# A change to a kernel

A Trainium2 kernel in raw Bass. Each change is traced through the code before it is run; then its result is given, and at the end why.

## The inputs

From the reference program:

~~~python
D_MODEL = 1024
BATCH = 1
SEQ = 256
DEPTH = 2
CHUNK = 64
EPS = 1e-6
ROPE_BASE = 10000.0
RET_HEADS = 4
RET_DIM = 128
RET_VDIM = 128
ATT_HEADS = 8
ATT_DIM = 64
ATT_LEFT_CHUNKS = 8
REL_CLIP = 128
REL_SIZE = CHUNK - 1 + REL_CLIP + 1
SB_HEADS = 16
SB_DIM = 64
SB_BLOCK = 128
N_EXPERTS = 16
N_GROUPS = 4
TOP_K = 2
D_EXPERT = 512
N_EVEN = (DEPTH + 1) // 2
N_ODD = DEPTH // 2
RET_W = RET_HEADS * RET_DIM
RET_VW = RET_HEADS * RET_VDIM
ATT_W = ATT_HEADS * ATT_DIM
EVEN_IN = 2 * RET_W + 2 * RET_VW + 3 * ATT_W
EVEN_MIX = RET_VW + ATT_W
EVEN_SPLITS = (RET_W, 2 * RET_W, 2 * RET_W + RET_VW, 2 * RET_W + 2 * RET_VW,
               2 * RET_W + 2 * RET_VW + ATT_W, 2 * RET_W + 2 * RET_VW + 2 * ATT_W)
SB_W = SB_HEADS * SB_DIM
ODD_IN = 3 * SB_W
HEAD_DIM = 64
N_A_LAYERS = DEPTH // 2
N_B_LAYERS = DEPTH - N_A_LAYERS
MEM_LEN = 256
MEM_HEADS = 4
MEM_W = MEM_HEADS * HEAD_DIM
RWKV_HEADS = (D_MODEL - MEM_W) // HEAD_DIM
RWKV_W = RWKV_HEADS * HEAD_DIM
BLOCK = 128
def setup_inputs(seed=0):
    out = dict(first_inputs(seed))
    for name, value in second_inputs(seed + 1).items():
        if name != "x":
            out[name + "_2"] = value
    return out
def setup_inputs(seed=0):
    import zlib
    import numpy as np
    out = dict(_drawn_inputs(seed))
    spreads = {}
    factors = {'att_q_norm_g': 8.0,
     'att_k_norm_g': 3.64,
     'ffn_pre_norm_2': 4.765,
     'mix_norm_2': 3.517,
     'ffn_post_norm_2': 5.769,
     'mem_norm_2': 8.0,
     'mem_q_norm_2': 8.0,
     'mem_k_norm_2': 8.0,
     'a_w_up_2': 5.368,
     'a_a0_2': 3.176,
     'a_kk_scale_2': 64.0,
     'a_k_a_2': 6.016,
     'a_lnx_g_2': 52.633,
     'a_lnx_b_2': 64.0,
     'b_q_norm_2': 8.0,
     'kv_norm_2': 22.355,
     'kv_k_norm_2': 21.697,
     'rel_bias_2': 17.36}
    for name, (base, spread) in spreads.items():
        noise = np.random.default_rng([zlib.crc32(name.encode()), seed]).standard_normal(out[name].shape)
        drawn = base * np.exp(spread * noise) if base else spread * noise
        out[name] = __import__('jax').numpy.asarray(drawn.astype(out[name].dtype))
    for name, factor in factors.items():
        out[name] = (out[name] * factor).astype(out[name].dtype)
    return out
~~~

## The kernel

This version passes the check below. Parts that the changes do not touch are left out, as marked.

~~~python
from contextlib import ExitStack
import math
import numpy as np
import concourse.bass as bass
from concourse import mybir
F32 = mybir.dt.float32
F32R = mybir.dt.float32r
BF16 = mybir.dt.bfloat16
U32 = mybir.dt.uint32
ALU = mybir.AluOpType
ACT = mybir.ActivationFunctionType
AX = mybir.AxisListType
P = 128
T = 256
NT = T // P
D = 1024
KD = D // P
# ... lines 18 to 20 left out
RAW = 3
PIECE = 2048
# ... lines 23 to 83 left out
class Plan:
    def __init__(self):
        self.pieces = []
        self.held = [None] * RAW
        self.loads = [0] * RAW
        self.slot = 0
        self.ada_order = []
# ... lines 91 to 97 stand in the diff
        self.pieces.append(dict(kind=kind, what=what, slot=s, after=[self.held[s]], landed=16 * self.loads[s]))
        self.held[s] = free
        self.slot = (s + 1) % RAW
    def rwkv(self):
        self.pieces.append(dict(kind="rwkv", what=0, slot=0, after=[self.held[0], self.held[1]], landed=0))
        self.held[0] = self.held[1] = ("rwkv_over", 1)
        self.slot = 2
    def ada(self, row, third):
# ... lines 106 to 127 stand in the diff
        order.append(("down", n - 1))
        for kind, c in order:
            self.split += 1
            self.add(kind, (name, c), ("w_lo", self.split))
        self.swi_chunks += n
def plan():
# ... lines 134 to 149 left out
    p.swiglu("pre1", FFN_CHUNKS)
    p.gemm("mem1", 512)
    p.gemm("b_q", D)
    p.gemm("b_out", D, 512)
    p.swiglu("post1", FFN_CHUNKS)
# ... lines 155 to 160 stand in the diff
         "n_mem1", "n_mix1", "n_post1"]
JOB_BASE = {"att": 0, "mem0": 16, "mem1": 24, "dil": 32}
def build(nc, a, out):
    ctx = ExitStack()
    with ctx:
# ... lines 166 to 168 left out
        def sem(name):
            if name not in sems:
                sems[name] = ctx.enter_context(nc.semaphore(name))
            return sems[name]
        scratch_bias = nc.dram_tensor("bias_rows", [20, 512], F32, kind="Internal").ap()
        ring = sb("ring", [P, RAW * PIECE])
        w_hi = sb("w_hi", [P, RAW, PIECE], F32R)
        w_lo = sb("w_lo", [P, RAW, PIECE], F32R)
        h_hi = sb("h_hi", [P, KD, T], F32R)
        h_lo = sb("h_lo", [P, KD, T], F32R)
# ... lines 179 to 195 left out
        def bank(b, n=1):
            return psum[:, b, :] if n == 1 else psum[:, b:b + n, :].rearrange("p b n -> p (b n)")
# ... lines 198 to 207 left out
        for nm, w in (("ident", 128), ("ones", 128), ("neg_from", 128), ("neg_ones", 128), ("chunk_incl", 128),
                      ("head_ones", 128), ("head_cols", 2), ("lower", 16)):
# ... lines 210 to 212 left out
        hT = view(HT, KD, T)
# ... lines 214 to 217 left out
        def piece(n):
            s = PL.pieces[n]["slot"]
            return ring[:, s * PIECE:(s + 1) * PIECE]
# ... lines 221 to 243 left out
        NSHIFT = {"n_even": mcols[:, 0, 0, :], "n_moe0": mcols[:, 0, 2, :], "n_odd": mcols[:, 1, 0, :],
# ... lines 245 to 334 left out
        JOBS = {"att": [("att", h, t) for h in range(8) for t in range(NT)],
# ... lines 336 to 338 left out
        def gemm_dst(name, c):
            lo = 512 * c
# ... lines 341 to 380 left out
        def _(sp):
# ... lines 382 to 391 left out
            def load(n, src, k):
                s = PL.pieces[n]["slot"]
                sp.dma_start(piece(n).rearrange("p (k n) -> p k n", k=k), src).then_inc(sem(f"landed{s}"), 16)
            def static_piece(n):
                pc = PL.pieces[n]
# ... lines 397 to 424 left out
            def ada_half(t, h, before):
                src = ada_1[:, t, h, :]
                sp.wait_ge(sem("ada_used"), ADA_PIECES + before)
                sp.dma_start(ada1, src).then_inc(sem("ada1_landed"), 16)
            def moe(name):
                s = PL.swi[name]
                layer, first = int(name[-1]), s["first"]
# ... lines 432 to 437 left out
                with sp.Fori(0, loops - 1) as i:
                    for q in range(4):
                        r = 2 + 3 * q
                        for j, (kind, e, half) in enumerate((("gate", 2 * i + 2 + (q + 1) // 2, (q + 1) % 2),
# ... lines 442 to 444 left out
                            sp.wait_ge(sem("w_lo"), s["split"] + 12 * i + 12 + r + j - 2)
# ... lines 446 to 472 left out
        def _(pl):
            pl.dma_start(cact[:, :], a["c"].rearrange("a (p t) -> p (a t)", t=KD)).then_inc(sem("c_in"), 16)
            pl.dma_start(x[:, :, :], a["x"].rearrange("a (t p) d -> p (a t) d", p=P)).then_inc(sem("x_in"), 16)
            pl.dma_start(keep[:, :], a["c_keep"]).then_inc(sem("keep_in"), 16)
            pl.dma_start(gcols[:, :, :], a["gain_cols"].rearrange("p (n k) -> p n k", k=KD)).then_inc(sem("cols_in"), 16)
# ... lines 478 to 495 left out
            pl.dma_start(view(WORK, 2176), a["c_even"]).then_inc(sem("even_in"), 16)
# ... lines 497 to 500 left out
            def toeplitz(dst, row, t):
# ... lines 502 to 508 stand in the diff
                    toeplitz(bias_att(h, t), h, t).then_inc(sem("bias_in"), 16)
            pl.dma_start(anti, a["c_anti"]).then_inc(sem("anti_in"), 16)
            pl.wait_ge(sem("bias_in"), 256)
            pl.wait_ge(sem("even_in"), 16)
# ... lines 513 to 523 left out
            pl.wait_ge(sem("norm_T"), 4 * (NORMS.index("n_mix0") + 1))
            pl.wait_ge(sem("heads_ok"), 3)
            pl.dma_start(rw_reset, a["c_reset"]).then_inc(sem("reset_in"), 16)
            pl.wait_ge(sem("x_new"), 7)
# ... lines 528 to 534 stand in the diff
                        toeplitz(bias_dil(g, h, t), 8 + 4 * g + h, t).then_inc(sem("bias2_in"), 16)
# ... lines 536 to 538 left out
        def blocks_tok(src, tiles, dst):
# ... lines 540 to 562 left out
        TR_BASE, n = {}, 0
        for nm, bl in TRS.items():
            TR_BASE[nm] = n
            n += len(bl)
        def tr_counts(nm):
            e = TR_BASE[nm] + len(TRS[nm])
# ... lines 569 to 576 stand in the diff
                for i, (srcs, _) in enumerate(TRS[nm]):
                    B = TR_BASE[nm] + i
                    e = B - 4
                    if e >= 0:
                        pe.wait_ge(sem("tr_act" if e % 2 == 0 else "tr_dve"), e // 2 + 1)
# ... lines 582 to 584 left out
            def transposed(nm):
                na, nd = tr_counts(nm)
                if na > 0:
                    pe.wait_ge(sem("tr_act"), na)
                if nd > 0:
                    pe.wait_ge(sem("tr_dve"), nd)
            def norm(nm):
# ... lines 592 to 600 left out
                pe.wait_ge(sem("norm_act"), 4 * (n + 1))
# ... lines 602 to 607 stand in the diff
                    if G >= 4:
                        for e in EVAC[G - 4]:
                            pe.wait_ge(sem(e[0]), e[1])
# ... lines 611 to 631 stand in the diff
                def zero_products(start):
# ... lines 633 to 635 left out
                        m.then_inc(sem("sums_done"), 1)
# ... lines 637 to 643 stand in the diff
                            pe.matmul(o, wh[:, k, fs], h_hi[:, k, :], start=k == 0, stop=False)
                            pe.matmul(o, wh[:, k, fs], h_lo[:, k, :], start=False, stop=False)
                            m = pe.matmul(o, wl[:, k, fs], h_hi[:, k, :], start=False, stop=k == KD - 1)
                    m.then_inc(sem("w_used"), 1)
# ... lines 648 to 654 stand in the diff
                            ts = slice(P * t, P * t + P)
                            for h in range(2):
                                o, hs = bank(2 * t + h), slice(512 * h, 512 * h + 512)
                                for lhs, rhs in ((hh, wh), (hh, wl), (hl, wh)):
                                    m = pe.matmul(o, lhs[:, f, ts], rhs[:, f, hs], start=False, stop=False,
                                                  skip_group_check=True)
                    m.then_inc(sem("w_used"), 1)
# ... lines 662 to 668 stand in the diff
                with pe.Fori(0, loops) as i:
# ... lines 670 to 680 left out
            def attention(kind, *ready):
                for r in ready:
                    pe.wait_ge(sem(r[0]), r[1])
                jobs, base = JOBS[kind], JOB_BASE[kind]
# ... lines 685 to 742 left out
            pe.wait_ge(sem("ada_used"), KD)
# ... lines 744 to 906 left out
            for g in range(3):
# ... lines 908 to 920 left out
                for l in range(5):
# ... lines 922 to 928 left out
                    for s in range(2):
# ... lines 930 to 932 left out
                        for m4 in range(4):
                            cols = slice(P * m4, P * m4 + P)
# ... lines 935 to 948 left out
            for c in range(4):
# ... lines 950 to 968 left out
                for i in range(6):
                    cols = slice(P * i, P * i + P)
# ... lines 971 to 976 left out
            for i in range(7):
# ... lines 978 to 988 left out
                if i >= 1:
# ... lines 990 to 993 left out
                    pair = slice(P * i1, P * i1 + P)
# ... lines 995 to 1024 left out
        def _(act):
# ... lines 1026 to 1030 left out
            def norm(nm):
# ... lines 1032 to 1047 left out
                for j in (0, 1, 4, 5):
                    b = j // 2
                    act.wait_ge(sem("norm_T"), 4 * n + b + 1)
                    shift = NSHIFT[nm][:, j:j + 1] if nm in NSHIFT else 0.0
                    act.activation(hT[:, j, :], bank(b)[:, T * (j % 2):T * (j % 2) + T], ACT.Identity, bias=shift,
# ... lines 1053 to 1064 stand in the diff
                        act.activation(d, ps[:, 0:d.shape[1]], ACT.Copy).then_inc(sem("ev_act"), 1)
                    elif kind == "feat":
                        act.activation(flat(dst[:, 0:2, :]), ps, ACT.Copy,
                                       scale=0.125 if c < 2 else 1.0).then_inc(sem("ev_act"), 1)
                    elif kind == "kv":
# ... lines 1070 to 1076 stand in the diff
                                act.wait_ge(sem("shift_mixed"), n - 3)
# ... lines 1078 to 1083 stand in the diff
                    if B % 2 == 0:
                        act.wait_ge(sem("tr_done"), B + 1)
                        act.activation(dst, bank(4 + B % 4)[:, 0:P * len(srcs)], ACT.Copy).then_inc(sem("tr_act"), 1)
            def heads(n):
# ... lines 1088 to 1109 stand in the diff
                s = PL.swi[nm]
                G0, U0 = s["base"], s["split"]
                def chunk(c, q, n, split):
                    act.wait_ge(sem("w_used"), U0 + n + 1)
                    act.wait_ge(sem("hid_ready"), max(G0 + c, 1) if isinstance(c, int) else G0 + c)
                    act.activation(flat(hid[q % 2]), bank(4 + 2 * (q % 2)), ACT.Silu).then_inc(sem("silu_done"), 1)
# ... lines 1116 to 1121 stand in the diff
                with act.Fori(0, loops) as i:
                    for q in range(4):
                        chunk(4 * i + q + 1, q + 1, 12 * i + 3 * q + 2,
                              lambda j: split_piece(nm, 3 * q + 2 + j, 12 * i + 3 * q + 2 + j, i))
# ... lines 1126 to 1128 left out
            def attention(kind):
                jobs, base = JOBS[kind], JOB_BASE[kind]
                for j in range(len(jobs) + 1):
                    J = base + j
                    if j < len(jobs):
# ... lines 1134 to 1139 left out
                        dst = att_p[:, j % 2, :].rearrange("p (s n) -> p s n", n=T)[:, 0:len(segs), 0:n]
# ... lines 1141 to 1154 left out
            def modulation(layer):
# ... lines 1156 to 1162 stand in the diff
            act.activation(proj_e[:, :, 1536:2048], proj_e[:, :, 1536:2048], ACT.Silu).then_inc(sem("even_gate"), 1)
            modulation(0)
            transposes("ret_qk")
            for h in range(4):
                act.wait_ge(sem("ret_pv"), h + 1)
                act.activation(xn[:, :, P * h:P * h + P], bank(2 + h % 2)[:, 0:T].rearrange("p (t n) -> p t n", t=NT),
                               ACT.Copy).then_inc(sem("ret_moved"), 1)
            heads(0)
# ... lines 1171 to 1191 stand in the diff
                    h = s_
# ... lines 1193 to 1198 left out
                if s_ >= 1:
                    h = s_ - 1
                    act.wait_ge(sem("sb_sums"), h + 1)
# ... lines 1202 to 1222 stand in the diff
            attention("mem0")
# ... lines 1224 to 1250 left out
            for g in range(3):
                for l in range(5):
                    for s in range(2):
# ... lines 1254 to 1257 left out
                        act.activation(flat(t_x[s]), bank(3 * s), ACT.Copy).then_inc(sem("rw_x"), 1)
                    if l == 0:
                        for s in range(2):
# ... lines 1261 to 1263 left out
                            for e in range(2):
                                o = P * i + 64 * e
                                m = act.activation(U[:, :, o:o + 64], src[:, e, :, 64 * e:64 * e + 64], ACT.Copy)
                            m.then_inc(sem("rw_u"), 1)
            for c in range(4):
                t, rows = c // 2, slice(64 * (c % 2), 64 * (c % 2) + 64)
                act.wait_ge(sem("rw_y_ps"), c + 1)
# ... lines 1271 to 1303 stand in the diff
            done = [0]
# ... lines 1305 to 1308 left out
            def norm(nm):
# ... lines 1310 to 1317 left out
                for j in (2, 3, 6, 7):
                    b = j // 2
                    dve.wait_ge(sem("norm_T"), 4 * n + b + 1)
                    if nm in NSHIFT:
                        m = dve.tensor_scalar(hT[:, j, :], bank(b)[:, T * (j % 2):T * (j % 2) + T], NGAIN[nm][:, j:j + 1],
                                              NSHIFT[nm][:, j:j + 1], ALU.mult, ALU.add)
                    else:
                        m = dve.tensor_scalar(hT[:, j, :], bank(b)[:, T * (j % 2):T * (j % 2) + T], NGAIN[nm][:, j:j + 1], None, ALU.mult)
# ... lines 1326 to 1338 stand in the diff
                        d = dst[:, 1, :]
                        dve.tensor_copy(d, ps[:, 0:d.shape[1]]).then_inc(sem("ev_dve"), 1)
                    elif kind == "feat":
                        dve.tensor_scalar(flat(dst[:, 2:4, :]), ps, 0.125 if c < 2 else 1.0, None, ALU.mult)\
                           .then_inc(sem("ev_dve"), 1)
                    elif kind == "kv":
                        for lo, hi, d, o in KV_PARTS[c]:
                            m = dve.tensor_copy(d[:, 1, o:o + hi - lo], ps[:, lo:hi])
                        m.then_inc(sem("ev_dve"), 1)
                    elif kind == "shift":
                        for f in range(4):
                            n = 4 * c + f
                            dve.wait_ge(sem("shift_mu"), n - n % 2 + 2)
                            m = dve.scalar_tensor_tensor(
                                out=F[:, n, :], in0=bank(pair + f // 2)[:, T * (f % 2):T * (f % 2) + T],
                                scalar=omu[:, n:n + 1], in1=sh_tmp[n % 4][:, 0:T], op0=ALU.mult, op1=ALU.add)
                            m.then_inc(sem("shift_mixed"), 1)
                    else:
                        cols = slice(512 * c, 512 * c + 512)
                        both = psum[:, pair:pair + 2, :]
                        if kind == "resid_g":
                            row = grow[dst[0]][0][:, cols].unsqueeze(1)
                            step(dve.tensor_tensor(xn[:, :, cols], both, bc(row, [P, NT, 512]), ALU.mult))
                            m = dve.tensor_tensor(x[:, :, cols], x[:, :, cols], xn[:, :, cols], ALU.add)
                        else:
                            m = dve.tensor_tensor(x[:, :, cols], x[:, :, cols], both, ALU.add)
                        if c == 1:
# ... lines 1366 to 1371 stand in the diff
                    if B % 2 == 1:
                        dve.wait_ge(sem("tr_done"), B + 1)
                        dve.tensor_copy(dst, bank(4 + B % 4)[:, 0:P * len(srcs)]).then_inc(sem("tr_dve"), 1)
            def heads(n, parts, width, gains, scale=1.0):
# ... lines 1376 to 1400 left out
            def attention(kind):
                jobs, base = JOBS[kind], JOB_BASE[kind]
                for j in range(len(jobs) + 2):
# ... lines 1404 to 1414 left out
                    if j >= 2:
# ... lines 1416 to 1418 left out
                        step(dve.reciprocal(erec[:, j % 2:j % 2 + 1], esum[:, (j - 2) % 4:(j - 2) % 4 + 1]))
# ... lines 1420 to 1432 stand in the diff
            def swiglu(nm):
                s = PL.swi[nm]
                G0, U0 = s["base"], s["split"]
# ... lines 1436 to 1438 left out
                def product(c, q, n, e):
                    dve.wait_ge(sem("silu_done"), G0 + c + 2)
                    dve.wait_ge(sem("w_used"), U0 + n + 1)
# ... lines 1442 to 1452 left out
                def ada_part(i, q):
                    dve.wait_ge(sem("ada1_landed"), 32 * i + 16 * q + 16)
                    half = acc[:, q * ADA_HALF:(q + 1) * ADA_HALF]
                    dve.scalar_tensor_tensor(out=half, in0=ada1, scalar=csilu[:, bass.ds(i, 1)], in1=half,
                                             op0=ALU.mult, op1=ALU.add).then_inc(sem("ada_used"), 1)
# ... lines 1458 to 1484 left out
                dve.wait_ge(sem("sums_done"), s["no"] + 1)
# ... lines 1486 to 1504 left out
            def ada_piece(n):
                no, row, third = PL.ada_order[n]
                dve.wait_ge(sem(f"landed{PL.pieces[no]['slot']}"), PL.pieces[no]["landed"])
                if row > 0:
                    dve.wait_ge(sem("ada_used"), n if third == 0 else n - 1)
                dve.scalar_tensor_tensor(out=acc_0[third], in0=piece(no), scalar=csilu[:, row:row + 1], in1=acc_0[third],
                                         op0=ALU.mult, op1=ALU.add).then_inc(sem("ada_used"), 1)
# ... lines 1512 to 1514 left out
            dve.tensor_tensor(view(WORK + 4768, 512)[0:12, :], bank(7)[0:12, :], view(WORK + 2176, 4, 512)[0:12, 3, :],
                              ALU.add).then_inc(sem("bias_rows"), 1)
            dve.wait_ge(sem("cols_in"), 80)
            dve.tensor_scalar(omu[:, :], rcols[:, 0:SHIFT_TILES], -1.0, 1.0, ALU.mult, ALU.add).then_inc(sem("hid_ready"), 1)
            dve.wait_ge(sem("silu_done"), 1)
            dve.wait_ge(sem("ada_b_in"), 48)
            for n in range(KD):
# ... lines 1522 to 1528 stand in the diff
            dve.wait_ge(sem("ev_act"), 7)
            dve.wait_ge(sem("ev_dve"), 7)
            dve.wait_ge(sem("even_in"), 16)
# ... lines 1532 to 1562 left out
            dve.tensor_tensor(xn[:, :, 0:512], xn[:, :, 0:512], proj_e[:, :, 1536:2048], ALU.mult)\
# ... lines 1564 to 1570 stand in the diff
                sel, cmp_, eq = rt[:, 32:64], rt[:, 64:192], rt[:, 192:320]
                rank, pick, gs = rt[:, 320:352], rt[:, 352:384], rt[:, 384:392]
                gpick, tot = rt[:, 392:400], rt[:, 400:402]
                step(dve.tensor_tensor(sel.rearrange("p (t e) -> p t e", t=NT), rt_sc.rearrange("p (t e) -> p t e", t=NT),
                                       bc(router_b[:, :].unsqueeze(1), [P, NT, NE]), ALU.add))
                def ranks(v, groups, out_):
                    n = 16 * groups
                    v3 = v.rearrange("p (g e) -> p g e", e=4)
                    other = bc(v3.unsqueeze(2), [P, groups, 4, 4])
                    own = bc(v3.unsqueeze(3), [P, groups, 4, 4])
# ... lines 1581 to 1604 left out
                for b in range(1, 8, 2):
                    dve.wait_ge(sem("comb_ps"), 8 * layer + b + 1)
# ... lines 1607 to 1619 stand in the diff
                if s_ < 16:
# ... lines 1621 to 1624 left out
                    dve.scalar_tensor_tensor(out=sb_sp[h % 2], in0=bank(h % 2)[:, 0:384], scalar=0.0, in1=sb_abs[h % 2],
                                             op0=ALU.max, op1=ALU.add).then_inc(sem("sb_soft"), 1)
# ... lines 1627 to 1638 left out
                if s_ >= 2:
                    h = s_ - 2
                    dve.wait_ge(sem("sb_pv"), h + 1)
# ... lines 1642 to 1659 stand in the diff
                    dve.wait_ge(sem(e[0]), e[1])
                mk = [mem_kv[:, t, 0:256].rearrange("p (h d) -> p h d", h=4) for t in range(NT)]
                dve.wait_ge(sem("norm_T"), 4 * (NORMS.index(f"n_mem{q}") + 1))
                heads(n, mk, 64, [(0, 4, 4 + q, 1.0)])
# ... lines 1664 to 1670 stand in the diff
            gemm("a_in")
# ... lines 1672 to 1674 left out
            for e in moved("a_in", 5):
                dve.wait_ge(sem(e[0]), e[1])
            mq = [q_mem_a[:, t, :].rearrange("p (h d) -> p h d", h=4) for t in range(NT)]
            dve.wait_ge(sem("norm_T"), 4 * (NORMS.index("n_mix0") + 1))
# ... lines 1679 to 1748 left out
            dve.wait_ge(sem("tr_act"), tr_counts("rw_v")[0])
            dve.wait_ge(sem("tr_act"), tr_counts("rw_k")[0])
# ... lines 1751 to 1767 left out
            for c in range(4):
# ... lines 1769 to 1772 left out
                dve.tensor_tensor(Z, bank(0, 2)[:, 0:768], U[:, t, :], ALU.add).then_inc(sem("rw_z"), 1)
# ... lines 1774 to 1839 left out
            step(dve.tensor_tensor(y_r, y_r, yc, ALU.add))
            dve.wait_ge(sem("rw_gate"), 1)
# ... lines 1842 to 1854 stand in the diff
            dve.wait_ge(sem("norm_T"), 4 * (NORMS.index("n_kv") + 1))
            heads(4, [kd[:, t, :].rearrange("p (h d) -> p h d", h=12) for t in range(NT)], 64, [(0, 12, 7, 1.0)])
            dve.memset(tiny[:, 160:161], 0.0).then_inc(sem("heads_ok"), 1)
# ... lines 1858 to 1869 stand in the diff
            dve.wait_ge(sem("norm_T"), 4 * (NORMS.index("n_mix1") + 1))
            heads(6, [q_d[:, t, :].rearrange("p (h d) -> p h d", h=16) for t in range(NT)], 64,
                  [(0, 12, 6, 0.125), (12, 16, 3, 0.125)])
            dve.memset(tiny[:, 160:161], 0.0).then_inc(sem("heads_ok"), 1)
# ... lines 1874 to 1884 stand in the diff
            "ffn_post_w_out_2", "mem_w_kv_2", "a_w_in_2", "a_w_up_2", "a_a_up_2", "a_g_up_2", "a_w_out_2", "b_w_q_2",
            "b_w_out_2", "kv_w_2", "rel_bias_2", "a_lnx_g_2", "a_lnx_b_2", "router_b"]
def kernel(**inputs):
# ... lines 1888 to 1891 left out
    def cols(v):
# ... lines 1893 to 1913 left out
~~~

## The check

Each version is built for the chip and then run in the instruction-level simulator with its race detector on. The run must end, and the outputs must be finite and agree with the reference within bounds. A version can fail by a data race, a semaphore race, a deadlock, NaN or inf, wrong values, a read of memory that it has not written, or a refusal by the build. The simulator fills memory that was never written with NaN and refuses most reads of bytes that still belong to an earlier tile. The race detector takes semaphore waits and drains, with what follows from them, as order. Queue order serves between TensorE's matmuls and transposes, except in the row-tile case below; on another engine it does not order a compute instruction's write after an earlier compute instruction's read, whatever the distance. It also counts as data races, when nothing orders them, two engines on one PSUM bank and 32-partition quadrant, reads included; two matmuls from different row tiles of one tiling mode into one bank and quadrant; and two Pool instructions in which different Q7 cores both read or both write the same 16 partitions, the cores being counted from each operand's start partition. A wait on an engine's compute instruction covers its earlier compute instructions. Most reads of SBUF or PSUM bytes last written under another tensor's name are refused, padding included.

## Change 1, to the kernel above

~~~diff
--- before.py
+++ after.py
@@ -91,7 +91,7 @@
         self.gemms = {}
         self.done_at = []
         self.swi = {}
-        self.gemm_chunks = self.gemm_pieces = self.swi_chunks = self.split = 0
+        self.gemm_chunks = self.swi_chunks = self.split = 0
     def add(self, kind, what, free):
         s = self.slot
         self.loads[s] += 1
@@ -106,22 +106,24 @@
         self.ada_order.append((len(self.pieces), row, third))
         self.add("ada", ADA_PER_ROW * row + third, ("ada_used", len(self.ada_order)))
     def gemm(self, name, width, cols=256, between=()):
-        g = dict(base=self.gemm_chunks, n=-(-width // 512), width=width, pieces=[], cols=cols)
+        g = dict(base=self.gemm_chunks, n=-(-width // 512), width=width, pieces=[], cols=cols, split=self.split)
         between = list(between)
         for o in range(0, width, cols):
-            self.gemm_pieces += 1
+            self.split += 1
             g["pieces"].append(len(self.pieces))
-            self.add("gemm", (name, o), ("gemm_done", self.gemm_pieces))
+            self.add("gemm", (name, o), ("w_lo", self.split))
             if between:
                 self.ada(*between.pop(0))
             if (o + cols) % 512 == 0 or o + cols >= width:
-                self.done_at.append(self.gemm_pieces)
+                self.done_at.append(self.split)
         for part in between:
             self.ada(*part)
         self.gemm_chunks += g["n"]
         self.gemms[name] = g
     def swiglu(self, name, n):
-        self.swi[name] = dict(base=self.swi_chunks, n=n, first=len(self.pieces), no=len(self.swi), split=self.split)
+        first = len(self.pieces)
+        self.swi[name] = dict(base=self.swi_chunks, n=n, first=first, no=len(self.swi), split=self.split,
+                              pieces=list(range(first, first + 3 * n)))
         order = [("gate", 0), ("up", 0)]
         for c in range(1, n):
             order += [("gate", c), ("up", c), ("down", c - 1)]
@@ -155,6 +157,13 @@
     return p
 PL = plan()
 SWIGLUS = list(PL.swi)
+STAGES = {**PL.gemms, **PL.swi}
+SPLITS = {"n_even": 4, "even_mix": 4, "n_moe0": 4, "n_odd": 4, "odd_mix": 4, "n_moe1": 4, "n_pre0": 4, "n_mem0": 4,
+          "n_mix0": 4, "a_mix": 4, "n_post0": 4, "n_kv": 4, "n_pre1": 4, "n_mem1": 4, "n_mix1": 4, "b_mix": 2,
+          "n_post1": 4}
+SPLIT_BASE = {nm: sum(list(SPLITS.values())[:i]) for i, nm in enumerate(SPLITS)}
+SPLIT_OF = {"even_in": "n_even", "even_out": "even_mix", "odd_in": "n_odd", "odd_out": "odd_mix", "mem0": "n_mem0",
+            "a_in": "n_mix0", "a_out": "a_mix", "kv": "n_kv", "mem1": "n_mem1", "b_q": "n_mix1", "b_out": "b_mix"}
 HT, XN, PROJ, ROWS, WORK = 0, 2048, 4096, 11264, 15360
 POOL = 24576
 NORMS = ["n_even", "n_moe0", "n_odd", "n_moe1", "n_pre0", "n_mem0", "n_mix0", "n_post0", "n_kv", "n_pre1",
@@ -502,7 +511,7 @@
                 n = P * (t + 1)
                 src = bass.AP(tensor=scratch_bias.tensor, offset=row * 512 + 128 - P * t, ap=[[1, P], [1, n]])
                 return pl.dma_start(dst, src)
-            pl.wait_ge(sem("gemm_done"), PL.done_at[PL.gemms["even_in"]["base"] + 6])
+            pl.wait_ge(sem("w_used"), PL.done_at[PL.gemms["even_in"]["base"] + 6])
             pl.wait_ge(sem("mod_rows"), 1)
             for h in range(8):
                 for t in range(NT):
@@ -528,7 +537,7 @@
             pl.dma_start(memx, a["mem_2"].rearrange("a (t p) d -> p (a t) d", p=P)).then_inc(sem("mem_in"), 16)
             pl.wait_ge(sem("x_new"), 8)
             pl.wait_ge(sem("heads_ok"), 5)
-            pl.wait_ge(sem("gemm_done"), PL.done_at[PL.gemms["b_q"]["base"]])
+            pl.wait_ge(sem("w_used"), PL.done_at[PL.gemms["b_q"]["base"]])
             for g in range(3):
                 for h in range(4):
                     for t in range(NT):
@@ -569,8 +578,6 @@
             return (e + 1) // 2, e // 2
         @block.tensor
         def _(pe):
-            def landed(n):
-                pe.wait_ge(sem(f"landed{PL.pieces[n]['slot']}"), PL.pieces[n]["landed"])
             def transposes(nm, *ready):
                 for r in ready:
                     pe.wait_ge(sem(r[0]), r[1])
@@ -602,6 +609,8 @@
                 pe.wait_ge(sem("norm_dve"), 4 * (n + 1))
             def gemm(nm):
                 g = PL.gemms[nm]
+                split = SPLIT_OF[nm]
+                pe.wait_ge(sem("h_split_lo"), SPLIT_BASE[split] + SPLITS[split])
                 for c in range(g["n"]):
                     G = g["base"] + c
                     kind = gemm_dst(nm, c)[0]
@@ -611,21 +620,20 @@
                     pair, cols = 2 * (G % 4), g["cols"]
                     ks = PIECE // cols
                     for o in range(512 * c, min(512 * c + 512, g["width"]), cols):
-                        no = g["pieces"][o // cols]
-                        landed(no)
-                        wt = piece(no).rearrange("p (k n) -> p k n", k=ks)
+                        n = g["split"] + o // cols
+                        pe.wait_ge(sem("w_lo"), n + 1)
+                        wh, wl = (w[:, n % 3, :].rearrange("p (k n) -> p k n", k=ks) for w in (w_hi, w_lo))
                         lo = o - 512 * c
-                        if kind in ("feat", "shift"):
-                            for f in range(2):
-                                dst = bank(pair + lo // 256)[:, T * f:T * f + T]
-                                for k in range(ks):
-                                    m = pe.matmul(dst, wt[:, k, P * f:P * f + P], hT[:, k, :], start=k == 0, stop=k == ks - 1)
-                        else:
-                            for t in range(NT):
-                                for k in range(ks):
-                                    m = pe.matmul(bank(pair + t)[:, lo:lo + cols], hT[:, k, P * t:P * t + P], wt[:, k, :],
-                                                  start=k == 0, stop=k == ks - 1)
-                        m.then_inc(sem("gemm_done"), 1)
+                        for f in range(2):
+                            fs = slice(P * f, P * f + P)
+                            dst = bank(pair + lo // 256)[:, T * f:T * f + T] if kind in ("feat", "shift") else \
+                                bank(pair + f)[:, lo:lo + cols]
+                            for k in range(ks):
+                                for q, (wt, ht) in enumerate(((wh, h_hi), (wh, h_lo), (wl, h_hi))):
+                                    lhs, rhs = (wt[:, k, fs], ht[:, k, :]) if kind in ("feat", "shift") else \
+                                        (ht[:, k, fs], wt[:, k, :])
+                                    m = pe.matmul(dst, lhs, rhs, start=k == 0 and q == 0, stop=k == ks - 1 and q == 2)
+                        m.then_inc(sem("w_used"), 1)
             def swiglu(nm):
                 s = PL.swi[nm]
                 G0, U0 = s["base"], s["split"]
@@ -637,7 +645,7 @@
                 def gate_up(c, q, n, j, r):
                     pe.wait_ge(sem("w_lo"), U0 + n + 1)
                     pe.wait_ge(sem("silu_done" if j == 0 else "hid_ready"), max(G0 + c, 1) if isinstance(c, int) else G0 + c)
-                    wh, wl = (w[:, r, :].rearrange("p (k n) -> p k n", k=KD) for w in (w_hi, w_lo))
+                    wh, wl = (w[:, (U0 + r) % 3, :].rearrange("p (k n) -> p k n", k=KD) for w in (w_hi, w_lo))
                     for f in range(2):
                         for k in range(KD):
                             o, fs = bank(4 + 2 * (q % 2) + j)[:, T * f:T * f + T], slice(P * f, P * f + P)
@@ -648,7 +656,7 @@
                 def down(c, q, n, r):
                     pe.wait_ge(sem("w_lo"), U0 + n + 1)
                     pe.wait_ge(sem("hid_ready"), G0 + c + 2)
-                    wh, wl = (w[:, r, :].rearrange("p (k n) -> p k n", n=D) for w in (w_hi, w_lo))
+                    wh, wl = (w[:, (U0 + r) % 3, :].rearrange("p (k n) -> p k n", n=D) for w in (w_hi, w_lo))
                     hh, hl = hid_hi[:, q % 2], hid_lo[:, q % 2]
                     for f in range(2):
                         for t in range(NT):
@@ -662,7 +670,7 @@
                 if XSEEN["n_" + nm] > 0:
                     pe.wait_ge(sem("x_new"), XSEEN["n_" + nm])
                 zero_products(True)
-                pe.wait_ge(sem("h_split_lo"), 4 * (s["no"] + 1))
+                pe.wait_ge(sem("h_split_lo"), SPLIT_BASE["n_" + nm] + 4)
                 gate_up(0, 0, 0, 0, 0)
                 gate_up(0, 0, 1, 1, 1)
                 loops = (s["n"] - 1) // 4
@@ -1053,12 +1061,16 @@
                                    scale=NGAIN[nm][:, j:j + 1]).then_inc(sem("norm_act"), 1)
             def gemm(nm):
                 g = PL.gemms[nm]
+                count = len(g["pieces"])
+                for k in range(1, min(3, count)):
+                    split_piece(nm, k, k)
                 for c in range(g["n"]):
                     G = g["base"] + c
                     kind, dst = gemm_dst(nm, c)
-                    if kind.startswith("resid"):
-                        continue
-                    act.wait_ge(sem("gemm_done"), PL.done_at[G])
+                    if 2 * c + 3 < count:
+                        split_piece(nm, 2 * c + 3, 2 * c + 3)
+                    if not kind.startswith("resid"):
+                        act.wait_ge(sem("w_used"), PL.done_at[G])
                     ps = bank(2 * (G % 4))
                     if kind == "copy":
                         d = dst[:, 0, :]
@@ -1070,7 +1082,7 @@
                         for lo, hi, d, o in KV_PARTS[c]:
                             m = act.activation(d[:, 0, o:o + hi - lo], ps[:, lo:hi], ACT.Copy)
                         m.then_inc(sem("ev_act"), 1)
-                    else:
+                    elif kind == "shift":
                         for f in range(4):
                             n = 4 * c + f
                             if n > 3:
@@ -1078,6 +1090,8 @@
                             tmp = sh_tmp[n % 4]
                             act.activation(tmp[:, 1:T + 1], bank(2 * (G % 4) + f // 2)[:, T * (f % 2):T * (f % 2) + T],
                                            ACT.Copy, scale=rcols[:, n:n + 1]).then_inc(sem("shift_mu"), 1)
+                    if 2 * c + 4 < count:
+                        split_piece(nm, 2 * c + 4, 2 * c + 4)
             def transposes(nm):
                 for i, (srcs, dst) in enumerate(TRS[nm]):
                     B = TR_BASE[nm] + i
@@ -1088,22 +1102,23 @@
                 act.wait_ge(sem("heads_var"), n + 1)
                 act.activation(hrstd, hvar, ACT.Sqrt).then_inc(sem("heads_rstd"), 1)
             def split_piece(nm, r, n, turn=0):
-                s = PL.swi[nm]
-                pc = PL.pieces[s["first"] + r]
+                s = STAGES[nm]
+                pc = PL.pieces[s["pieces"][r]]
                 act.wait_ge(sem(f"landed{pc['slot']}"), pc["landed"] + 64 * turn)
                 if not isinstance(n, int) or s["split"] + n > 2:
                     act.wait_ge(sem("w_used"), s["split"] + n - 2)
-                act.activation(w_hi[:, r % 3, :], piece(s["first"] + r), ACT.Copy).then_inc(sem("w_split_hi"), 1)
-            def before(nm):
-                split_piece(nm, 0, 0)
-                split_piece(nm, 1, 1)
+                act.activation(w_hi[:, (s["split"] + r) % 3, :], piece(s["pieces"][r]), ACT.Copy)\
+                   .then_inc(sem("w_split_hi"), 1)
             def split_h(nm):
-                n = NORMS.index("n_" + nm)
-                for b in (0, 2, 1, 3):
-                    if b == 0:
-                        act.wait_ge(sem("norm_act"), 4 * (n + 1))
-                    if b == 1:
-                        act.wait_ge(sem("norm_dve"), 4 * (n + 1))
+                if nm.startswith("n_"):
+                    n = NORMS.index(nm)
+                    own, other = [(b, "norm_act", 4 * n + 4) for b in (0, 2)], [(b, "norm_dve", 4 * n + 4) for b in (1, 3)]
+                else:
+                    n = TR_BASE[nm]
+                    own, other = ([(b, ("tr_act", "tr_dve")[(n + b) % 2], (n + b) // 2 + 1)
+                                   for b in range(SPLITS[nm]) if (n + b) % 2 == e] for e in range(2))
+                for b, written, count in own + other:
+                    act.wait_ge(sem(written), count)
                     act.activation(h_hi[:, 2 * b:2 * b + 2, :], hT[:, 2 * b:2 * b + 2, :], ACT.Copy)\
                        .then_inc(sem("h_split_hi"), 1)
             def swiglu(nm):
@@ -1116,6 +1131,7 @@
                     split(3)
                     split(4)
                     split(5)
+                split_piece(nm, 1, 1)
                 split_piece(nm, 2, 2)
                 chunk(0, 0, 0, lambda j: split_piece(nm, j, j) if j < 5 else None)
                 loops = (s["n"] - 1) // 4
@@ -1156,7 +1172,9 @@
                 act.wait_ge(sem("mod_rows"), layer + 1)
                 for j in range(2):
                     act.activation(grow[layer][j], bank(2 * j, 2), ACT.Copy).then_inc(sem("mod_rows_in"), 1)
+            split_piece("even_in", 0, 0)
             norm("n_even")
+            split_h("n_even")
             gemm("even_in")
             act.wait_ge(sem("ev_act"), 7)
             act.wait_ge(sem("ev_dve"), 7)
@@ -1171,21 +1189,25 @@
             heads(1)
             transposes("att_qk")
             attention("att")
+            split_piece("even_out", 0, 0)
             transposes("even_mix")
+            split_h("even_mix")
             def router(layer):
                 act.wait_ge(sem("router_ps"), layer + 1)
                 act.activation(rt_sc, bank(4)[:, 0:2 * NE], ACT.Sigmoid).then_inc(sem("router_sig"), 1)
                 for b in range(0, 8, 2):
                     act.wait_ge(sem("comb_ps"), 8 * layer + b + 1)
                     act.activation(flat(comb_b[:, 2 * b:2 * b + 2, :]), bank(b), ACT.Copy).then_inc(sem("comb_act"), 1)
-            before("moe0")
+            split_piece("moe0", 0, 0)
             norm("n_moe0")
-            split_h("moe0")
+            split_h("n_moe0")
             router(0)
             swiglu("moe0")
             act.wait_ge(sem("x_new"), 2)
             modulation(1)
+            split_piece("odd_in", 0, 0)
             norm("n_odd")
+            split_h("n_odd")
             gemm("odd_in")
             for s_ in range(17):
                 if s_ < 16:
@@ -1202,21 +1224,27 @@
                     if h > 1:
                         act.wait_ge(sem("sb_pv"), h - 1)
                     act.activation(sb_a[h % 2], bank(2 + h % 2)[:, 0:384], ACT.Exp).then_inc(sem("sb_exp"), 1)
+            split_piece("odd_out", 0, 0)
             transposes("odd_mix")
-            before("moe1")
+            split_h("odd_mix")
+            split_piece("moe1", 0, 0)
             norm("n_moe1")
-            split_h("moe1")
+            split_h("n_moe1")
             router(1)
             swiglu("moe1")
-            before("pre0")
+            split_piece("pre0", 0, 0)
             norm("n_pre0")
-            split_h("pre0")
+            split_h("n_pre0")
             swiglu("pre0")
+            split_piece("mem0", 0, 0)
             norm("n_mem0")
+            split_h("n_mem0")
             gemm("mem0")
             heads(2)
             transposes("mem0_k")
+            split_piece("a_in", 0, 0)
             norm("n_mix0")
+            split_h("n_mix0")
             gemm("a_in")
             heads(3)
             transposes("mem0_q")
@@ -1271,33 +1299,43 @@
                 act.activation(y_r[rows, t, :], bank(2, 2)[rows, 0:768], ACT.Copy).then_inc(sem("rw_y"), 1)
             act.wait_ge(sem("rw_yvar"), 1)
             act.activation(hrstd, hvar, ACT.Sqrt).then_inc(sem("rw_yrstd"), 1)
+            split_piece("a_out", 0, 0)
             transposes("a_mix")
-            before("post0")
+            split_h("a_mix")
+            split_piece("post0", 0, 0)
             norm("n_post0")
-            split_h("post0")
+            split_h("n_post0")
             swiglu("post0")
+            split_piece("kv", 0, 0)
             norm("n_kv")
+            split_h("n_kv")
             gemm("kv")
             heads(4)
             transposes("kd")
-            before("pre1")
+            split_piece("pre1", 0, 0)
             norm("n_pre1")
-            split_h("pre1")
+            split_h("n_pre1")
             swiglu("pre1")
+            split_piece("mem1", 0, 0)
             norm("n_mem1")
+            split_h("n_mem1")
             gemm("mem1")
             heads(5)
             transposes("mem1_k")
+            split_piece("b_q", 0, 0)
             norm("n_mix1")
+            split_h("n_mix1")
             gemm("b_q")
             heads(6)
             transposes("dil_q")
             attention("mem1")
             attention("dil")
+            split_piece("b_out", 0, 0)
             transposes("b_mix")
-            before("post1")
+            split_h("b_mix")
+            split_piece("post1", 0, 0)
             norm("n_post1")
-            split_h("post1")
+            split_h("n_post1")
             swiglu("post1")
         @block.vector
         def _(dve):
@@ -1326,13 +1364,15 @@
                     m.then_inc(sem("norm_dve"), 1)
             def gemm(nm):
                 g = PL.gemms[nm]
+                count = len(g["pieces"])
+                for k in range(1, min(3, count)):
+                    split_piece(nm, k, k)
                 for c in range(g["n"]):
                     G = g["base"] + c
                     kind, dst = gemm_dst(nm, c)
-                    if nm == "even_in":
-                        for n in range(KD + 2 * c, KD + 2 * c + 2):
-                            ada_piece(n)
-                    dve.wait_ge(sem("gemm_done"), PL.done_at[G])
+                    if 2 * c + 3 < count:
+                        split_piece(nm, 2 * c + 3, 2 * c + 3)
+                    dve.wait_ge(sem("w_used"), PL.done_at[G])
                     pair = 2 * (G % 4)
                     ps = bank(pair + 1)
                     if kind == "copy":
@@ -1366,6 +1406,8 @@
                             m.then_inc(sem("x_new"), 1)
                         else:
                             m.then_inc(sem("resid_first"), 1)
+                    if 2 * c + 4 < count:
+                        split_piece(nm, 2 * c + 4, 2 * c + 4)
             def transposes(nm):
                 for i, (srcs, dst) in enumerate(TRS[nm]):
                     B = TR_BASE[nm] + i
@@ -1420,13 +1462,20 @@
                         dve.tensor_scalar(o, bank(6 + j % 2)[:, 0:64], erec[:, j % 2:j % 2 + 1], None, ALU.mult)\
                            .then_inc(sem("att_o"), 1)
             def split_piece(nm, r, n):
-                s = PL.swi[nm]
+                s = STAGES[nm]
+                slot = (s["split"] + r) % 3
                 dve.wait_ge(sem("w_split_hi"), s["split"] + n + 1)
-                dve.tensor_tensor(w_lo[:, r % 3, :], piece(s["first"] + r), w_hi[:, r % 3, :].bitcast(F32),
+                dve.tensor_tensor(w_lo[:, slot, :], piece(s["pieces"][r]), w_hi[:, slot, :].bitcast(F32),
                                   ALU.subtract).then_inc(sem("w_lo"), 1)
+                if nm == "even_in":
+                    ada_piece(KD + n)
             def split_h(nm):
-                for i, b in enumerate((0, 2, 1, 3)):
-                    dve.wait_ge(sem("h_split_hi"), 4 * PL.swi[nm]["no"] + i + 1)
+                if nm.startswith("n_"):
+                    order = (0, 2, 1, 3)
+                else:
+                    order = sorted(range(SPLITS[nm]), key=lambda b: (TR_BASE[nm] + b) % 2)
+                for i, b in enumerate(order):
+                    dve.wait_ge(sem("h_split_hi"), SPLIT_BASE[nm] + i + 1)
                     dve.tensor_tensor(h_lo[:, 2 * b:2 * b + 2, :], hT[:, 2 * b:2 * b + 2, :],
                                       h_hi[:, 2 * b:2 * b + 2, :].bitcast(F32), ALU.subtract)\
                        .then_inc(sem("h_split_lo"), 1)
@@ -1522,7 +1571,9 @@
                 ada_piece(n)
             mod_cols(0, (0,), 1)
             dve.wait_ge(sem("keep_in"), 16)
+            split_piece("even_in", 0, 0)
             norm("n_even")
+            split_h("n_even")
             gemm("even_in")
             for n in range(KD + 14, ADA_PIECES):
                 ada_piece(n)
@@ -1564,7 +1615,9 @@
                .then_inc(sem("even_mixed"), 1)
             transposes("att_qk")
             attention("att")
+            split_piece("even_out", 0, 0)
             transposes("even_mix")
+            split_h("even_mix")
             gemm("even_out")
             def router(layer):
                 dve.wait_ge(sem("router_sig"), layer + 1)
@@ -1607,13 +1660,15 @@
                     dve.tensor_copy(flat(comb_b[:, 2 * b:2 * b + 2, :]), bank(b)).then_inc(sem("comb_dve"), 1)
             split_piece("moe0", 0, 0)
             norm("n_moe0")
-            split_h("moe0")
+            split_h("n_moe0")
             router(0)
             dve.memset(tiny[:, 160:161], 0.0).then_inc(sem("moe_ready"), 1)
             swiglu("moe0")
             mod_cols(1, (0, 1), 3)
             dve.wait_ge(sem("mod_rows_in"), 4)
+            split_piece("odd_in", 0, 0)
             norm("n_odd")
+            split_h("n_odd")
             gemm("odd_in")
             step(dve.memset(sb_zero, 0.0))
             for s_ in range(18):
@@ -1642,18 +1697,22 @@
                     dve.tensor_copy(xn[:, :, 64 * h:64 * h + 64],
                                     bank(4 + h % 2)[:, 0:128].rearrange("p (t d) -> p t d", t=NT))\
                        .then_inc(sem("sb_out"), 1)
+            split_piece("odd_out", 0, 0)
             transposes("odd_mix")
+            split_h("odd_mix")
             gemm("odd_out")
             split_piece("moe1", 0, 0)
             norm("n_moe1")
-            split_h("moe1")
+            split_h("n_moe1")
             router(1)
             swiglu("moe1")
             split_piece("pre0", 0, 0)
             norm("n_pre0")
-            split_h("pre0")
+            split_h("n_pre0")
             swiglu("pre0")
+            split_piece("mem0", 0, 0)
             norm("n_mem0")
+            split_h("n_mem0")
             gemm("mem0")
             def mem_keys(n, q):
                 for e in moved(f"mem{q}", 0):
@@ -1664,7 +1723,9 @@
                 dve.tensor_copy(mem_v, mem_kv[:, :, 256:512]).then_inc(sem("heads_ok"), 1)
                 transposes(f"mem{q}_k")
             mem_keys(2, 0)
+            split_piece("a_in", 0, 0)
             norm("n_mix0")
+            split_h("n_mix0")
             for z in sh_tmp:
                 m = dve.memset(z[:, 0:1], 0.0)
             step(m)
@@ -1842,13 +1903,17 @@
             step(dve.tensor_tensor(y_r, y_r, gate, ALU.mult))
             dve.memset(tiny[:, 161:162], 0.0).then_inc(sem("rwkv_over"), 1)
             dve.memset(tiny[:, 160:161], 0.0).then_inc(sem("rw_out"), 1)
+            split_piece("a_out", 0, 0)
             transposes("a_mix")
+            split_h("a_mix")
             gemm("a_out")
             split_piece("post0", 0, 0)
             norm("n_post0")
-            split_h("post0")
+            split_h("n_post0")
             swiglu("post0")
+            split_piece("kv", 0, 0)
             norm("n_kv")
+            split_h("n_kv")
             gemm("kv")
             for e in moved("kv", 2):
                 dve.wait_ge(sem(e[0]), e[1])
@@ -1858,12 +1923,16 @@
             transposes("kd")
             split_piece("pre1", 0, 0)
             norm("n_pre1")
-            split_h("pre1")
+            split_h("n_pre1")
             swiglu("pre1")
+            split_piece("mem1", 0, 0)
             norm("n_mem1")
+            split_h("n_mem1")
             gemm("mem1")
             mem_keys(5, 1)
+            split_piece("b_q", 0, 0)
             norm("n_mix1")
+            split_h("n_mix1")
             gemm("b_q")
             for e in moved("b_q", 1):
                 dve.wait_ge(sem(e[0]), e[1])
@@ -1874,11 +1943,13 @@
             transposes("dil_q")
             attention("mem1")
             attention("dil")
+            split_piece("b_out", 0, 0)
             transposes("b_mix")
+            split_h("b_mix")
             gemm("b_out")
             split_piece("post1", 0, 0)
             norm("n_post1")
-            split_h("post1")
+            split_h("n_post1")
             swiglu("post1")
 _WEIGHTS = ["x", "c", "ada_w", "ada_b", "even_w_in", "even_w_out", "odd_w_in", "odd_w_out", "router_w", "exp_w_gate",
             "exp_w_up", "exp_w_down", "mem_2", "ffn_pre_w_in_2", "ffn_pre_w_out_2", "ffn_post_w_in_2",
~~~

### Trace

**Step 1: the hunks in order.**
- Plan: `gemm_pieces` goes. Gemm pieces join the `split` count, free their ring slot on `("w_lo", self.split)`, and `done_at` stores `split`. `swi` entries gain `pieces`.
- Tables: `STAGES`, `SPLITS`, `SPLIT_BASE`, `SPLIT_OF`.
- Pool queue: two waits move from `gemm_done` to `w_used`.
- PE: `landed` goes. `gemm` waits `h_split_lo` and `w_lo`, issues three F32R products from `w_hi`, `w_lo`, `h_hi`, `h_lo`, and increments `w_used`. Swiglu slots become `(U0 + r) % 3`.
- ACT: `gemm` splits pieces, residual stages included. `split_piece` and `split_h` are generalised, and `before` is replaced by one split ahead of the norm and one inside `swiglu`.
- DVE: the same pattern, with `ada_piece(KD + n)` moved into `split_piece` for `even_in`.

**Step 2: numbering of split pieces.** `even_in` has width 3584 and 256-column pieces, so 14 pieces with split base 0. Chunk 0 gives `done_at` 2 and chunk 6 gives 14. PE does `m.then_inc(sem("w_used"), 1)` once per piece, so waiting for 2 means pieces 0 and 1. `even_out` starts at 14, and each swiglu's `split=self.split` includes all gemm pieces before it. The waits `U0 + n + 1` stay in one numbering. `b_out` with `cols=512` has two pieces, one per chunk, and `(o + cols) % 512 == 0` appends for each. The numbering agrees.

**Step 3: can a weight slot be overwritten early?** Piece g uses slot g % 3 on all three engines: PE `n % 3` with `n = g["split"] + o // cols`, ACT and DVE `(s["split"] + r) % 3`. For g = 3, ACT waits `w_used >= 3 - 2 = 1`, so PE has finished piece 0. PE had itself waited `w_lo >= 1`, so DVE's read of `w_hi` slot 0 is finished too. DVE writes `w_lo` slot 0 only after `w_split_hi >= 4`, which follows ACT's wait. For g = 13 the wait is 11, freeing piece 10, same slot 1. In ACT's and DVE's swiglu loops r and n differ by 12i, and 12 % 3 = 0, so the slot is unchanged. No unordered access here.

**Step 4: may the ring slot be reloaded too soon?** It is now released on `w_lo` rather than on the matmul. Its readers are ACT (copy into `w_hi`) and DVE (subtraction). DVE waits `w_split_hi` before subtracting, so the `w_lo` increment follows both reads. PE no longer reads `piece(no)` in gemm. DVE never waits `landed` itself for these, but ACT waits `landed{slot}` before the copy, and that carries over. `split_piece` closes it on both sides.

**Step 5: does the interleaved ada order deadlock `even_in`?** Plan order is gemm 0, ada 8, gemm 1, ada 9, gemm 2, and so on. With eight ada pieces in front, gemm 0 is ring piece 8, slot 2; ada 8 slot 0; gemm 1 slot 1; ada 9 slot 2, freed by `w_lo >= 1`; gemm 2 slot 0, freed by `ada_used >= 9`. DVE runs split 0 and then `ada_piece(8)` before the norm, so both releases come. Next it runs split 1, ada 9, split 2, ada 10. At chunk 0 ACT issues split 3 after `w_used >= 1`; DVE follows; both evacuate after `w_used >= 2`; then split 4. A middle chunk, c = 3, issues 9, evacuates after 8, and issues 10. At c = 6, 15 < 14 is false, and the loop ends. Ada 8 through 21 are consumed, and `range(KD + 14, ADA_PIECES)` takes the rest. The queues never face each other.

It writes `acc_0[third]`. `ada_order` itself is left out. The bias is in place by `dve.wait_ge(sem("ada_b_in"), 48)`. The `ada_used` waits count DVE's own increments in unchanged order. The allocation of `acc_0` is left out; nothing printed shows an overlap.

**Step 7: odd and short counts.** With an odd count the last chunk holds one piece. For 11 pieces, piece 10 is issued by `2 * c + 4` at c = 3, before chunk 5. For `b_out`, count is 2: `range(1, min(3, 2))` gives piece 1 and nothing more. PE uses `ks = 4`, reading `h_hi[:, 0:4]`; `b_mix` has 2 splits, covering rows 0 to 3. All rows read are written.

**Step 8: activation splits.** `SPLITS` lists 17 stages in the order in which ACT and DVE call `split_h`. For norms, ACT waits `norm_act` for b = 0, 2 and `norm_dve` for b = 1, 3, matching the writers j = 0, 1, 4, 5 and 2, 3, 6, 7. For transposes, block B even is ACT's and its count is B//2 + 1; odd is DVE's with the same count. DVE's stable `sorted(..., key=lambda b: (TR_BASE[nm] + b) % 2)` gives the identical order, so `SPLIT_BASE + i + 1` names the right block for an odd base as well. The contents of `TRS` are left out.

**Step 9: reuse of `hT`, `h_hi`, `h_lo`.** Can the next norm overwrite `hT` while DVE still reads it? PE's gemm waits `h_split_lo` in full, and its later `norm_T` or `tr_done` increments gate the next writers. The same chain shows PE finished with `h_hi` and `h_lo` before the next split. The final `w_used` of `even_in` therefore also implies finished `hT` readers, so the Pool queue's bias loads lose no order.

**Step 10: PSUM and operands.** Each output slice opens with `start=k == 0 and q == 0`. Per the Trainium skill's PSUM page, `first_mm` clears bits over the bank but leaves data. Groups in a bank run one after another, so a finished half survives the next start. The `EVAC[G - 4]` waits remain, and PE no longer reaches a gemm before the splits, hence before transpose banks are evacuated. Both operands are F32R tensors, as in swiglu. Product shapes: feature form 128x128 by 256, token form 128x128 by 256 or 512, within one bank. The dropped low-by-low product is small; outputs should stay near the previous ones.

**Step 11: residual stages and the rwkv gap.** ACT no longer skips them; it splits and does not wait for evacuation. `x_new` is still DVE's. `shift` on ACT is named explicitly, so residuals fall through. `shift_mixed` waits on ACT meet DVE evacuations whose splits come earlier on ACT. For `a_out`, piece 0 sits in slot 2 and needs only `w_lo`; pieces 1 and 2 need `rwkv_over`, raised by DVE before its split 0. In swiglu, ACT keeps the order 0, 1, 2, 3, matching DVE's count waits.

**Step 12: forecast.** No printed line gives a fault. The riskiest new access is PE's gemm read of the split weights while ACT refills a slot; `act.wait_ge(sem("w_used"), s["split"] + n - 2)` closes it. Residual doubt lies in unseen aliases and in rounding. The version is expected to pass.

Verdict before the run: it passes the check (chance of passing: 80 in 100).

### Result

The version deadlocked.

~~~text
DeadlockException: Deadlock detected!
simulate(): machine quiescent with 53 timeline(s) still parked — deadlock:
  core 0 I-12501: parked on SemWait { wait: SyncWait { sync_type: semaphore, id: 100, ant_name: Some("landed0"), wait_mode: sem_ge_imm, wait_value: Some(240), wait_reg: None }, receive_overhead_ns: 4 }
  core 0 I-134: parked on SemWait { wait: SyncWait { sync_type: semaphore, id: 104, ant_name: Some("w_lo"), wait_mode: sem_ge_imm, wait_value: Some(16), wait_reg: None }, receive_overhead_ns: 0 }
  core 0 I-14733: parked on SemWait { wait: SyncWait { sync_type: semaphore, id: 212, ant_name: Some("w_split_hi"), wait_mode: sem_ge_imm, wait_value: Some(16), wait_reg: None }, receive_overhead_ns: 7 }
[cut]
~~~

## Trying a fix

The message, which is cut, parks one wait on `landed0` at 240, one on `w_lo` at 16 and one on `w_split_hi` at 16. `even_in` has 14 pieces, so `even_out` starts at split 14 and count 16 is its piece 1. DVE's `gemm("even_out")` asks for that split and PE's gemm waits for its `w_lo`. ACT never makes it: after `split_h("even_mix")` its program goes straight to `split_piece("moe0", 0, 0)`, likely the `landed0` wait, whose ring slot likely waits for the same `w_lo`. ACT's gemm used to skip residual stages, so no call was needed. The change moved splits 1 onwards into gemm without adding calls. ACT must call it for `even_out`, and likewise for `odd_out`, `a_out` and `b_out`, right after each `split_h`, in DVE's order.

~~~diff
--- before.py
+++ after.py
@@ -1193,4 +1193,5 @@
             transposes("even_mix")
             split_h("even_mix")
+            gemm("even_out")
             def router(layer):
                 act.wait_ge(sem("router_ps"), layer + 1)
@@ -1228,4 +1229,5 @@
             transposes("odd_mix")
             split_h("odd_mix")
+            gemm("odd_out")
             split_piece("moe1", 0, 0)
             norm("n_moe1")
@@ -1303,4 +1305,5 @@
             transposes("a_mix")
             split_h("a_mix")
+            gemm("a_out")
             split_piece("post0", 0, 0)
             norm("n_post0")
@@ -1334,4 +1337,5 @@
             transposes("b_mix")
             split_h("b_mix")
+            gemm("b_out")
             split_piece("post1", 0, 0)
             norm("n_post1")
~~~

Each residual stage now gets all its high parts: pieces 1 to 3 for the 256-column stages, piece 1 for `b_out`. ACT's split 3 of `even_out` waits for `w_used` 15, which PE reaches from split 14 alone, so no cycle forms. The residual kinds match no evacuation branch on ACT, and no evacuation count changes. The run stopped at `even_out`, so later stages are untested; an alias or a count in left-out lines could still fail. Chance of passing: 80 in 100.

The patched version passed the check.

The run confirms that the deadlock is gone and that the outputs agree with the reference; the patched version was not run on a chip. The four calls cure the fault: ACT now makes the high parts that DVE and PE wait for, and no part of the change is given up. One sentence before the run needs a correction: the change did not move splits into `gemm` for these stages, since no gemm stage had splits before; it added them. The message names no engine, and that `landed0` at 240 belongs to the first piece of `moe0` stays inferred, because it rests on left-out plan lines. No run tested any of the four hunks alone. "pieces 1 to 3 for the 256-column stages" rests partly on left-out plan lines.

## Why change 1 failed

A wait for at least a count needs an engine that makes that increment without itself waiting behind the waiter. Before the change PE read the ring behind its own `landed` wait and DVE waited for `gemm_done`, so ACT had no part in the residual gemms. A chip would hang too: the Trainium skill's page on debugging hangs lists unsatisfiable semaphore waits as a cause.

The trace in hindsight. Step 11 went wrong: "ACT no longer skips them; it splits". It read the new body of ACT's `gemm` and assumed that ACT calls it for residual stages. The printed context showed otherwise: on ACT, `split_h("odd_mix")` is followed by `split_piece("moe1", 0, 0)`, while DVE has `gemm("odd_out")` in between. The same gap stood before `post0` and `post1`.

Step 1 had already written "residual stages included" from the function body alone. Step 3's slot rule and Step 4's reading of `split_piece` hold for pieces that ACT splits, but neither asked whether ACT reaches `even_out` piece 1. Step 5 matched producers and consumers through `even_in`, where ACT does call `gemm`, and stopped there; one stage further would have shown the deadlock. Step 8 compared the call order of `split_h` on the two engines; the same comparison for `gemm` was not made. Step 12's "No printed line gives a fault" was therefore false: the printed call lists of ACT and DVE show it, and the patched version differs only in the four calls that ACT's list lacked.

To carry over. When a change gives an engine new work inside a helper that it used to skip for some stages, check that engine's own call list for each of those stages, and match its semaphore increments against the other engine's waits one stage at a time.
